# FFN phase: source of the low-part accumulate DMAs, PSUM home of one Strassen-type product, placement of the second norm's scale, and event positions

A Trainium2 kernel in Tile, reviewed for correctness before it was run.

## The reference

~~~python
import math
import jax
import jax.numpy as jnp
from jax import lax
import numpy as np
D_MODEL = 1024
BATCH = 1
SEQ = 512
DEPTH = 1
DEC_BATCH = 8
DEC_SEQ = 16
PAST_LEN = 512
CHUNK = 64
LEFT_CHUNKS = 8
ATTN_REACH = LEFT_CHUNKS * CHUNK
D_SSM = D_MODEL // 2
D_ATTN = D_MODEL // 2
HEAD_DIM = 64
N_HEADS = D_ATTN // HEAD_DIM
MAX_REL = 128
N_REL = 2 * MAX_REL + 1
SSM_GROUP = 16
N_GROUPS = D_SSM // SSM_GROUP
SSM_STATE = 64
DT_MIN = 0.001
DT_MAX = 0.1
D_FF = ((8 * D_MODEL // 3 + 255) // 256) * 256
CONV_W = 3
D_IN = D_SSM + 3 * D_ATTN + 2 * D_MODEL
RMS_EPS = 1e-6
MASK_VALUE = -1e30
kernel_name = 'hybrid_s5_chunk_attn_convglu_stream_step'
def rms_norm(x, g):
    xf = x.astype(jnp.float32)
    y = xf * lax.rsqrt(jnp.mean(xf * xf, axis=-1, keepdims=True) + RMS_EPS)
    return (y * g.astype(jnp.float32)).astype(x.dtype)
def _linear_combine(left, right):
    a1, b1 = left
    a2, b2 = right
    return a1 * a2, a2 * b1 + b2
def s5_mixer(u, s0_re, s0_im, lam_re, lam_im, log_dt, b_re, b_im, c_re, c_im, d_skip):
    n, t, _ = u.shape
    f32 = jnp.float32
    uf = u.astype(f32).reshape(n, t, N_GROUPS, SSM_GROUP)
    lam = lax.complex(lam_re.astype(f32), lam_im.astype(f32))
    dt = jnp.exp(log_dt.astype(f32))[:, None]
    lam_bar = jnp.exp(lam * dt)
    b_mat = lax.complex(b_re.astype(f32), b_im.astype(f32))
    b_bar = ((lam_bar - 1.0) / lam)[..., None] * b_mat
    bu = jnp.einsum('ntgh,gph->ntgp', uf, b_bar)
    s0 = lax.complex(s0_re.astype(f32), s0_im.astype(f32))
    bu = bu.at[:, 0].add(lam_bar * s0)
    a = jnp.broadcast_to(lam_bar, (1, t) + lam_bar.shape)
    _, s = lax.associative_scan(_linear_combine, (a, bu), axis=1)
    c_mat = lax.complex(c_re.astype(f32), c_im.astype(f32))
    y = jnp.einsum('ntgp,ghp->ntgh', s, c_mat).real + d_skip.astype(f32) * uf
    s_last = s[:, -1]
    return y.reshape(n, t, D_SSM).astype(u.dtype), jnp.real(s_last), jnp.imag(s_last)
def rel_bias(table, q_off, k_off):
    rel = jnp.clip(q_off[:, None] - k_off[None, :], -MAX_REL, MAX_REL) + MAX_REL
    return table[:, rel].astype(jnp.float32)
def chunk_band_attention_prompt(q, k, v, table):
    n, s, h, dh = q.shape
    nc = s // CHUNK
    pad = LEFT_CHUNKS * CHUNK
    band = pad + CHUNK
    kp = jnp.pad(k, ((0, 0), (pad, 0), (0, 0), (0, 0)))
    vp = jnp.pad(v, ((0, 0), (pad, 0), (0, 0), (0, 0)))
    w = jnp.arange(band)
    bias = rel_bias(table, jnp.arange(CHUNK), w - pad)
    scale = HEAD_DIM ** -0.5
    def one_chunk(c):
        start = c * CHUNK
        qc = lax.dynamic_slice_in_dim(q, start, CHUNK, axis=1)
        kb = lax.dynamic_slice_in_dim(kp, start, band, axis=1)
        vb = lax.dynamic_slice_in_dim(vp, start, band, axis=1)
        sc = jnp.einsum('nihd,nkhd->nhik', qc, kb).astype(jnp.float32) * scale + bias
        valid = (start - pad + w) >= 0
        sc = jnp.where(valid, sc, MASK_VALUE)
        p = jax.nn.softmax(sc, axis=-1).astype(v.dtype)
        return jnp.einsum('nhik,nkhd->nihd', p, vb)
    out = lax.map(one_chunk, jnp.arange(nc))
    return out.transpose(1, 0, 2, 3, 4).reshape(n, s, h * dh)
def chunk_attention_sample(q, k, v, cache_k, cache_v, table):
    n, t, h, dh = q.shape
    w = cache_k.shape[1]
    kk = jnp.concatenate([cache_k.astype(k.dtype), k], axis=1)
    vv = jnp.concatenate([cache_v.astype(v.dtype), v], axis=1)
    k_off = jnp.concatenate([jnp.arange(w) - w, jnp.arange(t)])
    bias = rel_bias(table, jnp.arange(t), k_off)
    sc = jnp.einsum('nihd,nkhd->nhik', q, kk).astype(jnp.float32) * (HEAD_DIM ** -0.5) + bias
    p = jax.nn.softmax(sc, axis=-1).astype(v.dtype)
    return jnp.einsum('nhik,nkhd->nihd', p, vv).reshape(n, t, h * dh)
def causal_depthwise_conv(a, hist, taps, bias):
    t = a.shape[1]
    hp = jnp.concatenate([hist.astype(a.dtype), a], axis=1)
    y = bias
    for j in range(CONV_W):
        y = y + taps[j] * hp[:, j:j + t]
    return y, hp[:, hp.shape[1] - (CONV_W - 1):]
def hybrid_layer(x, ssm_re0, ssm_im0, past_k, past_v, conv_hist, p):
    n, t, _ = x.shape
    xn = rms_norm(x, p['g_mix'])
    z = xn @ p['w_in']
    cuts = [D_SSM, D_SSM + D_ATTN, D_SSM + 2 * D_ATTN, D_SSM + 3 * D_ATTN,
            D_SSM + 3 * D_ATTN + D_MODEL]
    u, q, k, v, g_ssm, g_att = jnp.split(z, cuts, axis=-1)
    y_ssm, s_re, s_im = s5_mixer(u, ssm_re0, ssm_im0, p['lam_re'], p['lam_im'], p['log_dt'],
                                 p['b_re'], p['b_im'], p['c_re'], p['c_im'], p['d'])
    gl = jax.nn.gelu(y_ssm) @ p['w_ssm_glu']
    br_ssm = gl[..., :D_MODEL] * jax.nn.sigmoid(gl[..., D_MODEL:])
    q = q.reshape(n, t, N_HEADS, HEAD_DIM)
    k = k.reshape(n, t, N_HEADS, HEAD_DIM)
    v = v.reshape(n, t, N_HEADS, HEAD_DIM)
    if past_k is None:
        att = chunk_band_attention_prompt(q, k, v, p['rel_bias'])
        keep = min(ATTN_REACH, t)
        new_k, new_v = k[:, t - keep:], v[:, t - keep:]
    else:
        att = chunk_attention_sample(q, k, v, past_k, past_v, p['rel_bias'])
        new_k, new_v = k, v
    br_att = att @ p['w_attn_up']
    mix = jax.nn.sigmoid(g_ssm) * br_ssm + jax.nn.sigmoid(g_att) * br_att
    h = x + mix @ p['w_o']
    hn = rms_norm(h, p['g_ffn'])
    up = hn @ p['w_up']
    a, b = jnp.split(up, [D_FF], axis=-1)
    c, new_conv = causal_depthwise_conv(a, conv_hist, p['conv_w'], p['conv_b'])
    out = h + (jax.nn.gelu(c) * b) @ p['w_down']
    return out, s_re, s_im, new_k, new_v, new_conv
def setup_inputs(seed: int = 0) -> dict:
    key = jax.random.key(seed)
    ks = jax.random.split(key, 32)
    f32 = jnp.float32
    def nrm(k, shape, s):
        return s * jax.random.normal(k, shape, f32)
    w_att = min(ATTN_REACH, PAST_LEN)
    n_idx = jnp.arange(SSM_STATE, dtype=f32)
    gp = (DEPTH, N_GROUPS, SSM_STATE)
    return {
        'x_prompt': nrm(ks[0], (BATCH, SEQ, D_MODEL), 1.0),
        'x_sample': nrm(ks[1], (DEC_BATCH, DEC_SEQ, D_MODEL), 1.0),
        'state_ssm_re': nrm(ks[2], (DEPTH, DEC_BATCH, N_GROUPS, SSM_STATE), 0.1),
        'state_ssm_im': nrm(ks[3], (DEPTH, DEC_BATCH, N_GROUPS, SSM_STATE), 0.1),
        'cache_attn_k': nrm(ks[4], (DEPTH, DEC_BATCH, w_att, N_HEADS, HEAD_DIM), 1.0),
        'cache_attn_v': nrm(ks[5], (DEPTH, DEC_BATCH, w_att, N_HEADS, HEAD_DIM), 1.0),
        'cache_conv': nrm(ks[6], (DEPTH, DEC_BATCH, CONV_W - 1, D_FF), 1.0),
        'g_mix': 1.0 + nrm(ks[7], (DEPTH, D_MODEL), 0.02),
        'w_in': nrm(ks[8], (DEPTH, D_MODEL, D_IN), D_MODEL ** -0.5),
        'ssm_lambda_re': -0.5 + nrm(ks[9], gp, 0.01),
        'ssm_lambda_im': math.pi * n_idx + nrm(ks[10], gp, 0.01),
        'ssm_log_dt': jax.random.uniform(ks[11], (DEPTH, N_GROUPS), dtype=f32,
                                         minval=math.log(DT_MIN), maxval=math.log(DT_MAX)),
        'ssm_b_re': nrm(ks[12], (DEPTH, N_GROUPS, SSM_STATE, SSM_GROUP), (2 * SSM_GROUP) ** -0.5),
        'ssm_b_im': nrm(ks[13], (DEPTH, N_GROUPS, SSM_STATE, SSM_GROUP), (2 * SSM_GROUP) ** -0.5),
        'ssm_c_re': nrm(ks[14], (DEPTH, N_GROUPS, SSM_GROUP, SSM_STATE), SSM_STATE ** -0.5),
        'ssm_c_im': nrm(ks[15], (DEPTH, N_GROUPS, SSM_GROUP, SSM_STATE), SSM_STATE ** -0.5),
        'ssm_d': nrm(ks[16], (DEPTH, N_GROUPS, SSM_GROUP), 1.0),
        'w_ssm_glu': nrm(ks[17], (DEPTH, D_SSM, 2 * D_MODEL), D_SSM ** -0.5),
        'attn_rel_bias': nrm(ks[18], (DEPTH, N_HEADS, N_REL), 0.1),
        'w_attn_up': nrm(ks[19], (DEPTH, D_ATTN, D_MODEL), D_ATTN ** -0.5),
        'w_o': nrm(ks[20], (DEPTH, D_MODEL, D_MODEL), D_MODEL ** -0.5),
        'g_ffn': 1.0 + nrm(ks[21], (DEPTH, D_MODEL), 0.02),
        'w_up': nrm(ks[22], (DEPTH, D_MODEL, 2 * D_FF), D_MODEL ** -0.5),
        'conv_w': nrm(ks[23], (DEPTH, CONV_W, D_FF), CONV_W ** -0.5),
        'conv_b': nrm(ks[24], (DEPTH, D_FF), 0.02),
        'w_down': nrm(ks[25], (DEPTH, D_FF, D_MODEL), D_FF ** -0.5),
        'g_final': 1.0 + nrm(ks[26], (D_MODEL,), 0.02),
    }
def reference(x_prompt, x_sample, state_ssm_re, state_ssm_im, cache_attn_k, cache_attn_v, cache_conv,
              g_mix, w_in, ssm_lambda_re, ssm_lambda_im, ssm_log_dt, ssm_b_re, ssm_b_im,
              ssm_c_re, ssm_c_im, ssm_d, w_ssm_glu, attn_rel_bias, w_attn_up, w_o,
              g_ffn, w_up, conv_w, conv_b, w_down, g_final):
    hp, hs = x_prompt, x_sample
    nb = x_prompt.shape[0]
    p_re, p_im, p_k, p_v, p_c = [], [], [], [], []
    s_re, s_im, s_k, s_v, s_c = [], [], [], [], []
    for l in range(DEPTH):
        prm = {
            'g_mix': g_mix[l], 'w_in': w_in[l],
            'lam_re': ssm_lambda_re[l], 'lam_im': ssm_lambda_im[l], 'log_dt': ssm_log_dt[l],
            'b_re': ssm_b_re[l], 'b_im': ssm_b_im[l], 'c_re': ssm_c_re[l], 'c_im': ssm_c_im[l],
            'd': ssm_d[l], 'w_ssm_glu': w_ssm_glu[l], 'rel_bias': attn_rel_bias[l],
            'w_attn_up': w_attn_up[l], 'w_o': w_o[l], 'g_ffn': g_ffn[l], 'w_up': w_up[l],
            'conv_w': conv_w[l], 'conv_b': conv_b[l], 'w_down': w_down[l],
        }
        zero_state = jnp.zeros((nb, N_GROUPS, SSM_STATE), jnp.float32)
        zero_conv = jnp.zeros((nb, CONV_W - 1, D_FF), x_prompt.dtype)
        hp, a_re, a_im, a_k, a_v, a_c = hybrid_layer(hp, zero_state, zero_state, None, None, zero_conv, prm)
        hs, b_re, b_im, b_k, b_v, b_c = hybrid_layer(hs, state_ssm_re[l], state_ssm_im[l],
                                                     cache_attn_k[l], cache_attn_v[l], cache_conv[l], prm)
        p_re.append(a_re); p_im.append(a_im); p_k.append(a_k); p_v.append(a_v); p_c.append(a_c)
        s_re.append(b_re); s_im.append(b_im); s_k.append(b_k); s_v.append(b_v); s_c.append(b_c)
    y_prompt = rms_norm(hp, g_final)
    y_sample = rms_norm(hs, g_final)
    new_ssm_re_prompt = jnp.stack(p_re)
    new_ssm_im_prompt = jnp.stack(p_im)
    new_k_prompt = jnp.stack(p_k)
    new_v_prompt = jnp.stack(p_v)
    new_conv_prompt = jnp.stack(p_c)
    new_ssm_re_sample = jnp.stack(s_re)
    new_ssm_im_sample = jnp.stack(s_im)
    new_k_sample = jnp.stack(s_k)
    new_v_sample = jnp.stack(s_v)
    new_conv_sample = jnp.stack(s_c)
    return (y_prompt, y_sample, new_ssm_re_prompt, new_ssm_im_prompt, new_k_prompt, new_v_prompt,
            new_conv_prompt, new_ssm_re_sample, new_ssm_im_sample, new_k_sample, new_v_sample,
            new_conv_sample)
_drawn_inputs = setup_inputs
def setup_inputs(seed=0):
    import zlib
    import numpy as np
    out = dict(_drawn_inputs(seed))
    spreads = {}
    factors = {'g_mix': 2.779,
     'ssm_lambda_re': 4.058,
     'ssm_c_re': 2.797,
     'ssm_c_im': 2.737,
     'attn_rel_bias': 8.0,
     'g_ffn': 2.741,
     'conv_b': 5.265,
     'g_final': 2.793}
    for name, (base, spread) in spreads.items():
        noise = np.random.default_rng([zlib.crc32(name.encode()), seed]).standard_normal(out[name].shape)
        drawn = base * np.exp(spread * noise) if base else spread * noise
        out[name] = jnp.asarray(drawn.astype(out[name].dtype))
    for name, factor in factors.items():
        out[name] = (out[name] * factor).astype(out[name].dtype)
    return out
~~~

## The kernel before

This version passed the check below.

Parts that the change does not touch are left out, as marked.

~~~python
import numpy as np
import concourse.bass as bass
import concourse.bacc as bacc
import concourse.tile as tile
from concourse import mybir
from concourse.bass_utils import run_bass_kernel_spmd
from contextlib import ExitStack
F32 = mybir.dt.float32
F32R = mybir.dt.float32r
I32 = mybir.dt.int32
AF = mybir.ActivationFunctionType
OP = mybir.AluOpType
PSUM = bass.MemoryType.PSUM
DRAM = bass.MemoryType.DRAM
T, NS, TS = 640, 8, 16
HT = 320
D, DFF = 1024, 2816
KD, KF = 8, 22
NC_ = 80
NEG = -1e30
EPS = 1e-6
MAGIC = 12582912.0
PARTS = (2, 4, 4, 4, 4, 4)
SEG_A = 384
U_U, U_V, U_K, U_Q, U_GS, U_GA = 0, 4, 8, 12, 16, 24
U_GLU, U_UP, U_O, U_F = 32, 40, 44, 52
U_D = [U_F + 44]
for _n in PARTS:
    U_D.append(U_D[-1] + _n)
N_UNITS = U_D[-1]
O_ORDER = (0, 4, 1, 5, 2, 6, 3, 7)
C_GM, C_GF, C_GO, C_CW, C_CB = 0, 8, 16, 24, 90
N_VEC = 112
def body(nc, tc, d, ctx):
    E = ctx.enter_context
    const = E(tc.tile_pool(name="const", bufs=1))
    wp = E(tc.tile_pool(name="wp", bufs=2))
    heap = E(tc.tile_pool(name="heap", bufs=40))
    psb = E(tc.tile_pool(name="psb", bufs=2, space=PSUM))
    pss = E(tc.tile_pool(name="pss", bufs=1, space=PSUM))
    dram = E(tc.tile_pool(name="dram", bufs=1, space=DRAM))
    E(tc.manual_schedule())
    V, A, G, PE, S = nc.vector, nc.scalar, nc.gpsimd, nc.tensor, nc.sync
# ... lines 44 to 47 left out
    def ht(dt=F32, w=T):
        return heap.tile([128, w], dt, tag="T", name=nm("h"))
    def bigps():
        return psb.tile([128, 2, 512], F32, tag="big", name=nm("pb"))
    def smps(tag):
        return pss.tile([128, 512], F32, tag=tag, name=nm(tag))
# ... lines 54 to 57 left out
    ident = const.tile([128, 128], F32, name="ident")
    ones = const.tile([128, 128], F32, name="ones")
    vec = const.tile([128, N_VEC], F32, name="vec")
    hist = const.tile([128, KF, NS, 2], F32, name="hist")
    RS = const.tile([128, T], F32, name="RS")
    rst = const.tile([128, 32], F32, name="rst")
    eps = const.tile([128, 1], F32, name="eps")
# ... lines 65 to 74 left out
    def load(u):
        if u < U_F:
            raws[u] = wp.tile([128, 1024], F32, tag="wr", bufs=3, name=nm("wr"))
            S.dma_start(raws[u], d["w"][u])
    def split_hi(u):
        if u < U_F:
            hi = wp.tile([128, 1024], F32R, tag="wh", name=nm("wh"))
            lo = wp.tile([128, 1024], F32R, tag="wl", name=nm("wl"))
# ... lines 83 to 107 left out
    def tick():
# ... lines 109 to 117 left out
        clock[0] += 1
    def slot(u, segs):
        later(0, lambda: load(u + 3))
        later(0, lambda: split_hi(u + 1))
        later(2, lambda: split_lo(u + 1))
        for s in segs:
            tick()
            s()
    def split_into(dst, src, scale, d_hi, d_lo):
        hi, lo = dst
        def f_hi():
# ... lines 129 to 139 left out
    def pair(pool=None):
        if pool is None:
            return (ht(F32R), ht(F32R))
        return tuple(pool.tile([128, T], F32R, tag="ce", name=nm("ce"), bufs=4) for _ in range(2))
    def stat_steps(pool, accs, out, col, n, tags):
        p1 = smps(tags[0])
        v = pool.tile([128, 5], F32, tag="sv", name=nm("sv"), bufs=2)
        psums = []
        r = pool.tile([128, 5], F32, tag="sr", name=nm("sr"), bufs=2)
# ... lines 149 to 174 left out
    usc = [dram.tile([128, 8 * NC_], F32, name=f"us{f}") for f in range(4)]
    ysc = [dram.tile([128, 8 * NC_], F32, name=f"ys{f}") for f in range(4)]
# ... lines 177 to 206 left out
    def s5():
        st = ExitStack()
        sp = st.enter_context(tc.tile_pool(name="ssm", bufs=1))
# ... lines 210 to 212 left out
        def small(n=16, dt=F32):
            return sp.tile([128, n], dt, name=nm("sm"))
        lam = sp.tile([128, 3, 16], F32, name="lam")
        bm, cm = (sp.tile([128, 2, 16, 16], F32, tag="bc", name=n, bufs=2) for n in ("bm", "cm"))
        SV = sp.tile([128, 2, 16, 89], F32, name="SV")
# ... lines 218 to 292 left out
        PW = sp.tile([128, 2, 9, 16], F32, name="PW")
# ... lines 294 to 298 left out
        tq = sp.tile([128, 4, 16], F32, name="tq")
# ... lines 300 to 311 left out
        PR = sp.tile([128, 2, 16, 8], F32, name="PR")
        PF = sp.tile([128, 2, 16, 8], F32, name="PF")
        L4 = sp.tile([128, 4, 2, 2, 16], F32, name="L4")
# ... lines 315 to 334 left out
        Bc = sp.tile([128, 2, 16], F32, name="Bc")
# ... lines 336 to 356 left out
        bb = sp.tile([128, 2, 16, 16], F32, tag="bb", name="bb")
        tb = sp.tile([128, 512], F32, tag="tb", name=nm("tb"))
# ... lines 359 to 371 left out
        def w1_ops(q):
            del ops[:]
            w1 = sp.tile([128, 2, 4, 8, 16], F32, tag="w", name=nm("w1"), bufs=3)
            tb = sp.tile([128, 512], F32, tag="tb", name=nm("tb"))
# ... lines 376 to 382 left out
        def tr(q, c):
            if c == 0:
                wts[q] = sp.tile([128, 2, 4, 128], F32, tag="wt", name=nm("wt"), bufs=2)
# ... lines 386 to 420 left out
        cs = [sp.tile([128, 32, 16], F32, tag="bc", name=nm("cs"), bufs=2) for _ in range(2)]
        for c in range(2):
            S.dma_start(cs[c], d["cs"][:, c])
        PB = sp.tile([128, 2, 4, 2, 4, 8], F32, tag="bb", name="PB")
# ... lines 425 to 436 left out
        def shift(q):
            ks = sp.tile([128, 8, 8, 16], F32, tag="ks", name=nm("ks"), bufs=2)
# ... lines 439 to 443 left out
        def kt(q):
            k = sp.tile([128, 8, 8, 16], F32, tag="wt", name=nm("KT"), bufs=2)
            A.activation(k.rearrange("p g j h -> p j g h"), kts[q], AF.Copy)
            kts[q] = k.rearrange("p g j h -> p g (j h)")
        def w2_ops(q):
            del ops[:]
            w2 = sp.tile([128, 8, 8, 16], F32, tag="w", name=nm("w2"), bufs=3)
            for g2 in range(2):
                tb = sp.tile([128, 512], F32, tag="tb", name=nm("tb"))
# ... lines 453 to 540 left out
    def stacks(hp):
        if hp > 3:
            return []
        k, q = (qk[0].tile([128, 2, 512], F32R, tag=t, name=nm(t), bufs=2) for t in ("ks", "qs"))
        kl = ht(F32R, 512).rearrange("p (a b) -> p a b", a=1)
        st_[hp] = (k, q)
        def hi(dst, src):
            for h2 in range(2):
                s = half(h2)
                A.activation(dst[s, h2, :], src[s, 0:512], AF.Copy)
        def lo(dst, src, h):
            for h2 in range(2):
                s = half(h2)
# ... lines 554 to 560 left out
    def attention():
        st = ExitStack()
        ap_ = st.enter_context(tc.tile_pool(name="attn", bufs=2))
# ... lines 564 to 576 left out
        ql = ap_.tile([128, 2, 512], F32R, name="ql", bufs=1)
# ... lines 578 to 583 left out
        def tiles():
            sb = ap_.tile([128, T], F32, tag="e", name=nm("sb"), bufs=4)
            mx = ap_.tile([128, 8], F32, tag="mx", name=nm("mx"), bufs=6)
# ... lines 587 to 591 left out
        def load_pb(h):
            if h < 8:
                pbs[h] = ap_.tile([128, 512], F32, tag="pb", name=nm("pb"))
                S.dma_start(pbs[h], d["pbias"][h])
        def prompt(t0, h, t):
# ... lines 597 to 614 left out
            def b():
# ... lines 616 to 619 left out
                m["eT"] = ap_.tile([128, 512], F32, tag="eT", name=nm("eT"), bufs=3)
# ... lines 621 to 637 left out
        def load_kv(hp, g4):
            if g4 == 0:
                sbs[hp] = ap_.tile([128, 576], F32, tag="sbias", name=nm("sbias"), bufs=1)
                S.dma_start(sbs[hp], d["sbias"][hp])
            kc, vc = [], []
            for i in range(2):
                k = ap_.tile([128, 2, 512], F32, tag="kc", name=nm("kc"), bufs=3)
                S.dma_start(k, d["kc"][hp, g4, :, 2 * i:2 * i + 2])
                kc.append(k)
            for i in range(2):
                v = ap_.tile([128, 2, 4, 128], F32, tag="vc", name=nm("vc"), bufs=3)
# ... lines 649 to 651 left out
        def sample(t0, hp, g4):
# ... lines 653 to 655 left out
            def a():
                kc = kvs[hp, g4][0]
                sc, sx = smps("sS"), smps("sX")
                for n in range(4):
                    PE.matmul(sc[32 * n:32 * n + 32, :], QB[:, hp, 4 * g4 + n].rearrange("p a b -> p (a b)"),
                              kc[n // 2][:, n % 2, :], start=True, stop=True, tile_position=(0, 32 * n))
                mm(sx[:, 0:64], QB[:, hp, 4 * g4:4 * g4 + 4].rearrange("p n a b -> p (n a b)"),
                   kT[hp][:, cols], True, True)
                sb, mx = tiles()
                V.tensor_tensor_reduce(sb[:, 0:512], sc, sbs[hp][:, 0:512], 1.0, -3.0e38,
# ... lines 666 to 669 left out
            def b():
                e, sx = m["e"], m["sx"]
                V.reciprocal(m["mx"][:, 4:5], m["mx"][:, 3:4])
                pt = smps("sT")
                for k in range(4):
                    PE.transpose(pt[:, k * 128:k * 128 + 128], e[:, k * 128:k * 128 + 128], ident)
                PE.transpose(sx[0:64, 64:192], e[:, 512:576], ident)
                m["eT"] = ap_.tile([128, 512], F32, tag="eT", name=nm("eT"), bufs=3)
                evac(m["eT"], pt)
                m["eN"] = ap_.tile([128, 128], F32, tag="eN", name=nm("eN"), bufs=1)
                V.tensor_copy(m["eN"][gs, :], sx[0:64, 64:192])
            def c():
# ... lines 682 to 691 left out
                m["on"] = ap_.tile([128, 128], F32, tag="on", name=nm("on"), bufs=1)
                V.tensor_scalar(m["on"], sx[:, 192:320], m["mx"][:, 4:5], None, op0=OP.mult)
            def e_():
                sx = m["sx"]
                PE.transpose(sx[:, 320:448], m["on"], ident)
                for h2 in range(2):
                    s = slice(64 * h2, 64 * h2 + 64)
                    evac(att[hp][s, cols].rearrange("p (n i) -> p n i", n=4),
                         sx[s, 320:448].rearrange("p (n a i) -> p n a i", n=4, a=2)[:, :, h2, :])
            at(t0, a)
# ... lines 702 to 707 left out
        QB = ap_.tile([128, 4, NS, 2, TS], F32, name="QB", bufs=1)
        G.memset(QB, 0.0)
        for hp in range(4):
            for h2 in range(2):
                s = slice(64 * h2, 64 * h2 + 64)
                V.tensor_copy(QB[s, hp, :, h2, :], qT[hp][s, 512:640].rearrange("p (n i) -> p n i", n=8))
            if hp == 0:
# ... lines 715 to 718 left out
        for hp in range(4):
            for t in range(4):
                ms = []
                for h2 in range(2):
# ... lines 723 to 725 left out
                    t0 += 3
                    if t == 1 and h2 == 1:
                        at(t0, lambda hp=hp: nxt.__setitem__(0, stacks(hp + 1)))
                        for j in range(4):
                            at(t0 + (1, 3, 5, 7)[j], lambda j=j: nxt[0] and nxt[0][j]())
                prompt_pv(t0 - 3 + 12, hp, t, ms)
                if t == 3 and hp < 3:
                    at(t0, lambda hp=hp: q_low(hp + 1))
                if t % 2:
# ... lines 735 to 740 left out
        def load_y():
            if len(ys) < 4:
                y = ap_.tile([128, T], F32, tag="e", name=nm("y"), bufs=4)
                S.dma_start(y.rearrange("p (j c) -> p j c", j=8), shuffled(ysc[len(ys)]))
                ys.append(y)
        for t in range(t0 + 15):
# ... lines 747 to 752 left out
        for f in range(4):
            pv, sv = scan_order(ys[f])
            g = ap_.tile([128, T], F32, tag="e", name=nm("g"), bufs=4)
# ... lines 756 to 758 left out
            A.activation(p[0], g, AF.Copy)
            V.tensor_tensor(p[1], g, p[0].bitcast(F32), op=OP.subtract)
            yh.append(p)
            load_y()
# ... lines 763 to 765 left out
    def side_work():
        qk[0] = qctx.enter_context(tc.tile_pool(name="qk", bufs=1))
# ... lines 768 to 773 left out
    xin = xctx.enter_context(tc.tile_pool(name="xin", bufs=1))
    acc = xin.tile([128, T], F32, name="acc")
    A.activation(rst[:, 0:8], ones[:, 0:8], AF.Sqrt)
    xs = [xin.tile([128, T], F32, name=f"x{k}") for k in range(KD)]
    for u in range(2):
        raws[u] = wp.tile([128, 1024], F32, tag="wr", bufs=3, name=nm("wr"))
    c0, c1, c2 = slice(0, 128), slice(128, 512), slice(512, 1024)
    def load_cols(u, c):
        S.dma_start(raws[u][:, c], d["w"][u, :, c])
# ... lines 783 to 796 left out
    for u in range(2):
        pairs[u] = (wp.tile([128, 1024], F32R, tag="wh", name=nm("wh")),
                    wp.tile([128, 1024], F32R, tag="wl", name=nm("wl")))
    def split_cols(u, c):
        A.activation(pairs[u][0][:, c], raws[u][:, c], AF.Copy)
        V.tensor_tensor(pairs[u][1][:, c], raws[u][:, c], pairs[u][0][:, c].bitcast(F32), op=OP.subtract)
    def split_x(k, parts=(slice(0, T),)):
        g = vcol(C_GM + k)
        h, l = pair()
        for s in parts:
            A.activation(h[:, s], xs[k][:, s], AF.Copy, scale=g)
            V.scalar_tensor_tensor(l[:, s], xs[k][:, s], g, h[:, s].bitcast(F32), op0=OP.mult, op1=OP.subtract)
        xh.append((h, l))
    def square(k):
        q = xin.tile([128, T], F32, tag="q" + "ap"[k % 2], name=nm("q"), bufs=2)
        A.activation(q if k else acc, xs[k], AF.Square)
        if k:
            V.tensor_tensor(acc, acc, q, op=OP.add)
    def square_h(pool, acc, src, first):
        if first:
            A.activation(acc, src, AF.Square)
        else:
            q = pool.tile([128, T], F32, tag="q", name=nm("q"), bufs=2)
            A.activation(q, src, AF.Square)
            V.tensor_tensor(acc, acc, q, op=OP.add)
    split_cols(0, c0)
    split_x(0, (slice(0, HT), slice(HT, T)))
    split_cols(1, c0)
    split_cols(0, c1)
    ps01 = [bigps(), bigps()]
    for k in range(KD):
        if k:
# ... lines 829 to 847 left out
    split_lo(2)
    st = stat_steps(xin, [acc], RS, 0, 5, ("sS", "sT", "sS"))
    st[0]()
    later(1, st[1])
# ... lines 852 to 854 left out
    def proj(u, acts, evac, ps=None):
        ps = ps or bigps()
        slot(u, [lambda k=k: mm3(ps, u, k, acts[k], k == 0, k == KD - 1) for k in range(KD)])
        later(0, lambda: evac(ps))
    proj(2, xh, lambda ps: u_evac(2, ps), (smps("sP"), smps("sX")))
    xctx.close()
    side[0] = side_work()
    proj(3, xh, lambda ps: u_evac(3, ps))
    def v_units():
        vt_.extend(ht(F32, 512) for _ in range(5))
        b0, b1 = bigps(), bigps()
        banks = [b0[:, 0], b0[:, 1], b1[:, 0], b1[:, 1], smps("sX")]
        def seg(j, t, i):
            hi, lo = (z[:, i * 512:(i + 1) * 512] for z in pairs[U_V + j])
            k = 2 * j + i
            s = slice(t * 128, t * 128 + 128)
            mm(banks[t], xh[k][0][:, s], hi, k == 0, False)
            mm(banks[t], xh[k][0][:, s], lo, False, False)
            mm(banks[t], xh[k][1][:, s], hi, False, k == KD - 1)
            if k == KD - 1 and t in (1, 3, 4):
                def ev():
                    for t_ in ((0, 1), (2, 3), (4,))[t // 2]:
                        A.activation(vt_[t_], banks[t_], AF.Copy, scale=rst[:, t_:t_ + 1])
                        G.dma_start(d["o_v"][t_], vt_[t_])
                later(0, ev)
        for j in range(4):
            slot(U_V + j, [lambda t=t, i=i: seg(j, t, i) for t in range(5) for i in range(2)])
    def qk_evac(f, ps, dst, scale):
        o = ht()
        if scale is None:
            V.tensor_tensor(two(o), ps[:, :, :HT], two(RS), op=OP.mult)
            G.dma_start(d["o_k"][f], o)
        else:
            V.scalar_tensor_tensor(two(o), ps[:, :, :HT], scale, two(RS), op0=OP.mult, op1=OP.mult)
        dst.append(o)
    v_units()
# ... lines 891 to 895 left out
    def gate_evac(ps):
        o = ht()
        V.tensor_tensor(two(o), ps[:, :, :HT], two(RS), op=OP.mult)
        gates.append(o)
    for i in range(16):
        proj(U_GS + i, xh, gate_evac)
    n = 0
    while side[0] is not None:
        n += 1
        if next(side[0], "end") == "end":
# ... lines 906 to 908 left out
    mp = mctx.enter_context(tc.tile_pool(name="mix", bufs=2))
    def sigmoid(t):
        A.activation(t, t, AF.Sigmoid)
    def glu(i):
        pa, pb = bigps(), bigps()
        def ev_b():
            s = mp.tile([128, T], F32, tag="sB", name=nm("sB"))
            A.activation(two(s), pb[:, :, :HT], AF.Sigmoid)
            later(2, lambda: V.tensor_tensor(gates[i], gates[i], s, op=OP.mult))
        def seg(k):
            if k < 4:
                mm3(pa, U_GLU + i, k, yh[k], k == 0, k == 3)
            else:
                mm3(pb, U_GLU + i, k, yh[k - 4], k == 4, k == 7)
        later(2, lambda: sigmoid(gates[i]))
# ... lines 924 to 937 left out
    def up(u):
        pp = [bigps(), bigps()]
        def ev(j):
            i = 2 * u + j
# ... lines 942 to 955 left out
    h2 = xctx2.enter_context(tc.tile_pool(name="heap2", bufs=1))
    wf = xctx2.enter_context(tc.tile_pool(name="wf", bufs=2))
    fp = xctx2.enter_context(tc.tile_pool(name="ffn", bufs=1))
    h_, X = [None] * 8, [None] * 4
    xr = {}
    NA = 2 + 512 + NS * 18
    L = NA - 2
    tmp = fp.tile([128, NA + L + 2 * T], F32, name="tmp")
    a_t, c_t = tmp[:, 0:NA], tmp[:, NA:NA + L]
    g_t, b_t = tmp[:, NA + L:NA + L + T], tmp[:, NA + L + T:NA + L + 2 * T]
    u2 = fp.tile([128, HT], F32, name="u2")
    RM = fp.tile([128, T], F32, name="RM")
    oc = fp.tile([128, KF, 18], F32, name="oc")
    asm = a_t[:, 514:NA].rearrange("p (n s) -> p n s", n=NS)
    lo_, hi_ = slice(0, HT), slice(HT, T)
    u3 = g_t[:, lo_]
    def load_x(j):
        if j < 8:
            i = O_ORDER[j]
            xr[i] = ht() if j < 6 else (g_t, b_t)[j - 6]
            S.dma_start(xr[i], d["x"][i])
    def mid():
        return h2.tile([128, T], F32, tag="m", name=nm("m"), bufs=4)
    def sq(i):
        if i == 0:
            A.activation(RM, h_[i], AF.Square)
        else:
            q = c_t[:, 0:T] if i in (3, 7) else ht()
            A.activation(q, h_[i], AF.Square)
            V.tensor_tensor(RM, RM, q, op=OP.add)
    mids = {}
    def half_parts(p, src, s, d_lo):
        A.activation(p[0][:, s], src, AF.Copy)
        later(d_lo, lambda: V.tensor_tensor(p[1][:, s], src, p[0][:, s].bitcast(F32), op=OP.subtract))
        return p[0][:, s], p[1][:, s]
    def sums_1(k):
        B1, t13 = mid(), mid()
        mids[k] = B1, t13
        A.activation(B1, h_[k], AF.Copy, scale=vcol(C_GF + k))
        b = ht(F32R)
        p = (ht(F32R), ht(F32R))
        A.activation(b[:, lo_], B1[:, lo_], AF.Copy)
        V.tensor_tensor(t13[:, lo_], B1[:, lo_], B1[:, hi_], op=OP.subtract)
        later(1, lambda: V.tensor_tensor(b[:, hi_], B1[:, lo_], b[:, lo_].bitcast(F32), op=OP.subtract))
        X[k] = {"B11": (b[:, lo_], b[:, hi_]), "t1": half_parts(p, t13[:, lo_], lo_, 1), "p": p}
    def sums_2(k):
# ... lines 1002 to 1004 left out
        e, w = (ht(F32R), ht(F32R)), (ht(F32R), ht(F32R))
        A.activation(B2, h_[k + 4], AF.Copy, scale=vcol(C_GF + k + 4))
        V.tensor_tensor(t13[:, hi_], B2[:, hi_], B1[:, hi_], op=OP.subtract)
        V.scalar_tensor_tensor(t24[:, lo_], t13[:, lo_], -1.0, B2[:, hi_], op0=OP.mult, op1=OP.subtract)
        V.tensor_tensor(t24[:, hi_], t24[:, lo_], B2[:, lo_], op=OP.add)
        x["t3"] = half_parts(p, t13[:, hi_], hi_, 1)
# ... lines 1011 to 1013 left out
    def o_evac(j, ps):
        i = O_ORDER[j]
        h = h2.tile([128, T], F32, tag="h", name=nm("h"), bufs=8)
        V.tensor_tensor(two(h), ps[:, :, :HT], two(xr[i]), op=OP.add)
        load_x(j + 2)
        h_[i] = h
        if i < 4:
            sums_1(i)
        else:
            sums_2(i - 4)
        later(4, lambda: sq(i))
    load_x(0)
    load_x(1)
    def o_proj(j):
        ps = bigps()
        slot(U_O + j, [lambda k=k: mm3(ps, U_O + j, k, mixh[k], k == 0, k == 7) for k in range(8)])
        later(0, lambda: o_evac(j, ps))
    def norm2():
        v, r = rst[:, 24:29], rst[:, 16:21]
        y, q, rm = rst[:, 0:5], rst[:, 8:13], rst[:, 16:21]
        p1 = bigps()[:, 0]
        def s0():
            for t in range(5):
                mm(p1[:, 2 * t:2 * t + 2], RM[:, t * 128:t * 128 + 128], ones[:, 0:2], True, True)
            A.activation(r, p1[:, 0:10:2], AF.Sqrt, scale=1.0 / D, bias=eps)
            V.tensor_scalar(v, p1[:, 0:10:2], -0.5 / D, -0.5 * EPS, op0=OP.mult, op1=OP.add)
        def s1():
# ... lines 1041 to 1046 left out
        def s2(c, out):
            p2 = bigps()
            for t in range(5):
                mm(p2[:, t // 4, (t % 4) * 128:(t % 4) * 128 + 128],
                   rst[:, c + t:c + t + 1].to_broadcast([128, 128]), ident, True, True)
            A.activation(out[:, 0:512], p2[:, 0], AF.Copy)
            A.activation(out[:, 512:640], p2[:, 1, 0:128], AF.Copy)
        return s0, s1, lambda: s2(0, RS), lambda: s2(16, RM)
    c0 = clock[0] + 64
    segs = []
    def at(pos, fn):
        events.setdefault(c0 + pos, []).append(fn)
    def c_sample(c):
        return bass.AP(tensor=c.tensor, offset=c.offset + 514, ap=[c.ap[0], [18, NS], [1, TS]])
    R = {}
    ops = {}
    held = {}
    def load_raw(key, u, cols=slice(0, 1024)):
        if key in (("1", 0), ("2", 0)):
            R[key] = tmp[:, 1024 * (key[0] == "2"):][:, 0:1024]
            S.dma_start(R[key], d["w"][u])
            return
        n = cols.stop - cols.start
        R[key] = wp.tile([128, 1024], F32, tag="wr", bufs=3, name=nm("wr"))[:, 0:n]
        S.dma_start(R[key], d["w"][u, :, cols])
    RING = {"w": (wp, "wh", "wl", 1024, 2), "f": (wf, "fh", "fl", 1024, 2)}
    def parts(ring, key, src, again=None):
        if ring == "m":
            t = [mid().bitcast(F32R)[:, 0:512] for _ in range(4)]
            for i in range(2):
                A.activation(t[2 + i], src[:, 512 * i:512 * i + 512], AF.Copy, scale=-1.0)
                A.activation(t[i], src[:, 512 * i:512 * i + 512], AF.Copy)
                G.dma_start(t[2 + i], src[:, 512 * i:512 * i + 512], accum_op=OP.add)
            ops[key] = [(t[0], t[2]), (t[1], t[3])]
            return
        pool, th, tl, width, bufs = RING[ring]
        n = src.shape[-1]
        hi, lo = (pool.tile([128, width], F32R, tag=t, name=nm(t), bufs=bufs)[:, 0:n] for t in (th, tl))
        A.activation(lo, src, AF.Copy, scale=-1.0)
        A.activation(hi, src, AF.Copy)
        G.dma_start(lo, src if again is None else again, accum_op=OP.add)
        ops[key] = [(hi[:, c:c + 512], lo[:, c:c + 512]) for c in range(0, n, 512)]
    def parts_g(f):
        src = R["2", f][:, 512:1024]
        hi, lo = (wf.tile([128, 512], F32R, tag=t, name=nm(t), bufs=1) for t in ("gh", "gl"))
        A.activation(hi, src, AF.Copy)
        ops["g", f] = [(hi, lo)]
    def parts_g_lo(f):
        (hi, lo), = ops["g", f]
        V.tensor_tensor(lo, R["2", f][:, 512:1024], hi.bitcast(F32), op=OP.subtract)
    ssum = {}
    def sums_a(f):
        t = fp.tile([128, 1024], F32, tag="sa", name=nm("s"), bufs=1)
# ... lines 1100 to 1102 left out
    def sums_b(f):
        t = fp.tile([128, 1024], F32, tag="sb", name=nm("s"), bufs=1)
        V.tensor_tensor(t[:, 0:512], R["1", f][:, 0:512], R["2", f][:, 0:512], op=OP.add)
        V.tensor_tensor(t[:, 512:1024], ssum["s", f][:, 512:1024], R["1", f][:, 512:1024], op=OP.add)
        ssum["t", f] = t
    HOME = {"A11": ("a", 0), "A12": ("a", 1), "s1": ("s", 0), "s2": ("s", 1), "s3": ("t", 0), "s4": ("t", 1),
            "A22": ("g", 0)}
    PRODUCTS = (("A11", "B11", "sS"), ("s1", "t1", "sP"), ("s2", "t2", "sT"), ("A12", "B21", "sS"),
                ("s3", "t3", "sX"), ("A22", "t4", "sT"), ("s4", "B22", "sX"))
    def up_seg(f, n, half):
        w, x, b = PRODUCTS[n]
        if half == 0:
            held[b] = smps(b)
        ps = held[b][:, :HT]
        kind, part = HOME[w]
        hi, lo = ops[kind, f][part]
        for k in (2 * half, 2 * half + 1):
            xh_, xl_ = X[k][x]
            c = slice(128 * k, 128 * k + 128)
            mm(ps, hi[:, c], xh_, k == 0, False)
            mm(ps, hi[:, c], xl_, False, False)
            mm(ps, lo[:, c], xh_, False, k == 3)
    def b_(n):
        return held[n][:, :HT]
    at(0, lambda: G.memset(a_t[:, 0:2], 0.0))
    def gate(f):
        G.tensor_copy(asm[:, :, 0:2], hist[:, f])
        V.tensor_tensor(u3, b_("sT"), u3, op=OP.subtract)
        V.tensor_tensor(a_t[:, 2:514], g_t[:, 0:512], RS[:, 0:512], op=OP.mult)
        V.tensor_tensor(asm[:, :, 2:18], g_t[:, 512:640].rearrange("p (n i) -> p n i", n=NS),
                        RS[:, 512:640].rearrange("p (n i) -> p n i", n=NS), op=OP.mult)
    def conv(f, j):
        if j == 0:
            G.tensor_copy(oc[:, f, 0:2], a_t[:, 512:514])
            G.tensor_copy(oc[:, f, 2:18].rearrange("p (n s) -> p n s", n=NS), asm[:, :, 16:18])
            V.tensor_scalar(c_t, a_t[:, 0:L], vcol(C_CW + 3 * f), vcol(C_CB + f), op0=OP.mult, op1=OP.add)
        else:
            V.scalar_tensor_tensor(c_t, a_t[:, j:L + j], vcol(C_CW + 3 * f + j), c_t, op0=OP.mult, op1=OP.add)
    def gelu():
        A.activation(g_t[:, 0:512], c_t[:, 0:512], AF.Gelu_apprx_tanh)
        A.activation(g_t[:, 512:640].rearrange("p (n i) -> p n i", n=NS), c_sample(c_t), AF.Gelu_apprx_tanh)
    cs = {}
    def product(f, j):
        if j < 3:
            cs[f] = (ht(F32R), ht(F32R))
        else:
            cs[f] = tuple(h2.tile([128, T], F32R, tag="m", name=nm("m"), bufs=4) for _ in range(2))
        V.tensor_tensor(g_t, g_t, b_t, op=OP.mult)
        A.activation(cs[f][0], g_t, AF.Copy)
    def product_lo(f):
        V.tensor_tensor(cs[f][1], g_t, cs[f][0].bitcast(F32), op=OP.subtract)
    downs = {}
    def block(key, n):
        c = 128 * (n % 4)
        return [t[:, c:c + 128] for t in ops[key][n // 4]]
    def down_seg(i, key, o, k, n, pair_):
        if k == 0:
            downs[i] = bigps()
        z = block(key, o * n + k)
        ps = downs[i]
        hs = (lo_, hi_)
        xh_, xl_ = cs[pair_]
        for h in range(2):
            mm(ps[:, h, :HT], z[0], xh_[:, hs[h]], k == 0, False)
        for h in range(2):
            mm(ps[:, h, :HT], z[0], xl_[:, hs[h]], False, False)
        for h in range(2):
            mm(ps[:, h, :HT], z[1], xh_[:, hs[h]], False, k == n - 1)
    def down_evac(i):
        V.tensor_tensor(two(h_[i]), downs[i][:, :, :HT], two(h_[i]), op=OP.add)
    def prep(f, q, qp):
        if f == 0:
            p = (-61, -59, -46, -44, (-42, "f"), (-36, "f"), (-8, "w"), -30, -28)
        elif f == 1:
            p = (-29, -21, -12, 8, (6, "m"), (3, "w"), (10, "f"), 12, 13)
        elif f == 2:
            p = (5, 7, 15, 20, (17, "f"), (14, "w"), (22, "m"), 26, 28)
        elif f == 3:
            p = (24, 30, 35, 37, (37, "f"), (36, "w"), (42, "f"), 40, 42)
        else:
            e = q - qp > 18
            p = (qp - 4, qp - 2, qp + 4, qp + 6, (qp + 6, "f"), (qp + 8, "w"), (qp + (17 if e else 14), "f"),
                 qp + 12, qp + (17 if e else 13))
        u = U_F + 2 * f
        at(p[0], lambda: load_raw(("1", f), u))
        at(p[1], lambda: load_raw(("2", f), u + 1))
        at(p[2], lambda: sums_a(f))
        at(p[3], lambda: sums_b(f))
        at(p[4][0], lambda: parts(p[4][1], ("s", f), ssum["s", f]))
        at(p[5][0], lambda: parts(p[5][1], ("a", f), R["1", f], d["w"][u]))
        at(p[6][0], lambda: parts(p[6][1], ("t", f), ssum["t", f]))
        at(p[7], lambda: parts_g(f))
        at(p[8], lambda: parts_g_lo(f))
    f0, prev, qp = 0, None, 0
    for p, nf in enumerate(PARTS):
        for j in range(nf):
            f = f0 + j
            q = len(segs)
            prep(f, q, qp)
            qp = q
            order = [(n, half) for n in range(7) for half in range(2)]
            if f == 0:
                order = [(n, half) for half in range(2) for n in (0, 1, 2, 4)] + [(n, half) for n in (3, 5, 6)
                                                                                  for half in range(2)]
            for n, half in order:
                segs.append(lambda f=f, n=n, half=half: up_seg(f, n, half))
            if f == 0:
                at(5, lambda: A.activation(b_t[:, lo_], b_("sS"), AF.Copy))
                at(7, lambda: V.tensor_tensor(u2, b_("sT"), b_t[:, lo_], op=OP.add))
                at(10, lambda: V.tensor_tensor(b_t[:, lo_], b_("sS"), b_t[:, lo_], op=OP.add))
                m = 8
            else:
                at(q + 2, lambda: A.activation(u2, b_("sS"), AF.Copy))
                at(q + 8, lambda: V.tensor_tensor(b_t[:, lo_], b_("sS"), u2, op=OP.add))
                at(q + 8, lambda: V.tensor_tensor(u2, b_("sT"), u2, op=OP.add))
                m = q + 10
            at(m, lambda: V.tensor_tensor(u3, b_("sX"), u2, op=OP.add))
            at(m, lambda: V.scalar_tensor_tensor(g_t[:, hi_], b_("sP"), -1.0, u3, op0=OP.mult,
                                                 op1=OP.subtract))
            at(m, lambda: V.tensor_tensor(u2, b_("sP"), u2, op=OP.add))
            e = q + 2 * (f == 0)
            at(e + 12, lambda f=f: gate(f))
            for t in range(3):
                at(e + 13 + t, lambda f=f, t=t: conv(f, t))
            at(q + 14, lambda: V.tensor_tensor(b_t[:, hi_], b_("sX"), u2, op=OP.add))
            at(e + 16, gelu)
            at(e + 17, lambda f=f, j=j: product(f, j))
            at(e + 18, lambda f=f: product_lo(f))
            if prev is not None:
                pf, pn = prev
                per = 8 // nf
                w = per * pn * 128
                u = U_D[p - 1] + (j * w) // 1024
                cols = slice((j * w) % 1024, (j * w) % 1024 + w)
                at(q - 7 if f > 2 else 20, lambda f=f, u=u, cols=cols: load_raw(("d", f), u, cols))
                at(q + 1 if f > 2 else 23, lambda f=f, u=u, cols=cols: parts("w", ("d", f), R["d", f],
                                                                             d["w"][u, :, cols]))
                for o in range(per):
                    i = j * per + o
                    for k in range(pn):
                        segs.append(lambda i=i, f=f, o=o, k=k, pn=pn, pf=pf: down_seg(i, ("d", f), o, k, pn, pf + k))
                    at(len(segs), lambda i=i: down_evac(i))
        prev = (f0, nf)
        f0 += nf
    for j, fn in enumerate(norm2()):
        at((9, 10, 13, 15)[j], fn)
    for i in range(8):
        at((20, 26, 34, 40, 48, 54, 62, 68)[i], lambda i=i: V.tensor_tensor(h_[i], h_[i], RM, op=OP.mult))
    q = len(segs)
    pf, pn = prev
    tail = {}
    for n, (lp, pr, ring) in enumerate(((q - 24, q - 14, "w"), (q - 22, q - 13, "f"), (q - 14, q - 6, "f"),
                                        (q - 8, q + 1, "w"))):
        at(lp, lambda n=n: load_raw(("x", n), U_D[-2] + n))
        at(pr, lambda n=n, ring=ring: parts(ring, ("x", n), R["x", n], d["w"][U_D[-2] + n]))
        for o in range(2):
            tail[2 * n + o] = (("x", n), o)
    for j in range(8):
        o_proj(j)
    for sfn in segs:
        tick()
        sfn()
    segs = ((0, SEG_A), (SEG_A, T))
    accs = [ht(), ht()]
    last = [ht(), ht()]
    def fin_evac(sg, i, ps):
        a, b = segs[sg]
        hs = h_[i][:, a:b]
        V.tensor_tensor(hs, ps, hs, op=OP.add)
        def sq():
            if i == 0:
                A.activation(accs[sg][:, 0:b - a], hs, AF.Square)
            elif i == 7:
                A.activation(last[sg][:, 0:b - a], hs, AF.Square)
            else:
                q = ht()
                A.activation(q[:, 0:b - a], hs, AF.Square)
                V.tensor_tensor(accs[sg][:, 0:b - a], accs[sg][:, 0:b - a], q[:, 0:b - a], op=OP.add)
        (later if sg == 0 else now)(1, sq)
    def now(n, fn):
        fn()
    def fin_out(sg, i, rs):
        a, b = segs[sg]
        o = ht()
        V.scalar_tensor_tensor(o[:, 0:b - a], h_[i][:, a:b], vcol(C_GO + i), rs, op0=OP.mult, op1=OP.mult)
        (S if i % 2 == 0 or sg == 0 else nc.scalar).dma_start(d["o_y"][i, :, a:b], o[:, 0:b - a])
    def fin_stat(sg):
        a, e = segs[sg]
        n, t0 = (e - a) // 128, a // 128
        p1 = smps("sS")
        v, r, w = rst[:, 24:24 + n], rst[:, 16:16 + n], rst[:, 20:20 + n]
        y, ys = rst[:, 13:13 + n], rst[:, 27:27 + n]
        def s0():
# ... lines 1296 to 1298 left out
            V.tensor_tensor(w, p1[:, 0:2 * n:2], rst[:, 8 + t0:8 + t0 + n], op=OP.mult)
            A.activation(r, w, AF.Sqrt, scale=1.0 / D, bias=eps)
            V.tensor_scalar(v, w, -0.5 / D, -0.5 * EPS, op0=OP.mult, op1=OP.add)
        def s1():
# ... lines 1303 to 1307 left out
        def s2():
            p2 = smps("sT" if sg == 0 else "sX")
            for t in range(n):
                mm(p2[:, t * 128:t * 128 + 128], rst[:, 27 + t:28 + t].to_broadcast([128, 128]), ident, True, True)
            if sg == 0:
                A.activation(RS[:, a:e], p2[:, 0:e - a], AF.Copy)
            return p2
        return s0, s1, s2
    cur = {}
    def fin_mm(sg, b):
        i, k = divmod(b, pn)
        if k == 0:
            cur[i] = bigps()
        a, e = segs[sg]
        ps = cur[i][:, 0, 0:e - a]
        key, o = tail[i]
        hi, lo = block(key, o * pn + k)
        ch, cl = cs[pf + k]
        mm(ps, hi, ch[:, a:e], k == 0, False)
        mm(ps, hi, cl[:, a:e], False, False)
        mm(ps, lo, ch[:, a:e], False, k == pn - 1)
        if k == pn - 1:
            later(0, lambda: fin_evac(sg, i, ps))
            if i == 7:
                st = fin_stat(sg)
                if sg == 0:
                    for j, f in enumerate(st):
                        later(4 + 2 * j, f)
                    for j in range(8):
                        later(10 + 2 * j, lambda j=j: fin_out(0, j, RS[:, a:e]))
                else:
                    fin.extend(st)
    fin = []
# ... lines 1341 to 1362 left out
def layout(i):
# ... lines 1364 to 1383 left out
    f0 = 0
    for n in PARTS:
        un.append(_units(c(db[:, f0:f0 + n]).reshape(-1, 128, 128)))
        f0 += n
# ... lines 1388 to 1401 left out
    cp = [i["ssm_c_" + n][0].transpose(0, 2, 1).reshape(4, 4, 2, 64, 16).transpose(3, 0, 2, 1, 4)
          for n in ("re", "im")]
    o["cs"] = c(np.stack([np.stack(cp), np.stack(cp[::-1])], 2).reshape(128, 2, 32, 16))
    dd = np.zeros((8, 16, 32, 16), np.float32)
    ar = np.arange(16)
# ... lines 1407 to 1428 left out
OUTS = {"o_y": (8, 128, T), "o_k": (4, 128, T), "o_v": (5, 128, 512), "o_s": (128, 2, 16, 9), "o_c": (128, KF, 18)}
def build(arrays):
    nc = bacc.Bacc("TRN2", target_bir_lowering=False, num_devices=1)
    d = {}
    for name, a in arrays.items():
        d[name] = nc.dram_tensor("in_" + name, a.shape, mybir.dt.from_np(a.dtype), kind="ExternalInput").ap()
    for name, s in OUTS.items():
        d[name] = nc.dram_tensor(name, s, F32, kind="ExternalOutput").ap()
# ... lines 1437 to 1460 left out
~~~

## The change

The low halves of the split weights are now built by an accumulate DMA that reads the raw tile already in SBUF, so the weights are not fetched from DRAM a second time. For f of 3, 4 and 5 the split of `R["1", f]` runs in two column halves so that the first half's DMA starts earlier. The A22 product of the first two feature blocks moves to the large PSUM pool, which is nearly idle there, so it need not wait for `sT` to be drained. The gated products of the first six blocks are scaled by `RS` directly, so the multiplications of `h_` by `RM` can move out of the busy opening stretch to the evacuations of the third part.

~~~diff
--- before.py
+++ after.py
@@ -1069,9 +1069,9 @@
         n = cols.stop - cols.start
         R[key] = wp.tile([128, 1024], F32, tag="wr", bufs=3, name=nm("wr"))[:, 0:n]
         S.dma_start(R[key], d["w"][u, :, cols])
     RING = {"w": (wp, "wh", "wl", 1024, 2), "f": (wf, "fh", "fl", 1024, 2)}
-    def parts(ring, key, src, again=None):
+    def parts(ring, key, src, cuts=1):
         if ring == "m":
             t = [mid().bitcast(F32R)[:, 0:512] for _ in range(4)]
             for i in range(2):
                 A.activation(t[2 + i], src[:, 512 * i:512 * i + 512], AF.Copy, scale=-1.0)
@@ -1081,11 +1081,12 @@
             return
         pool, th, tl, width, bufs = RING[ring]
         n = src.shape[-1]
         hi, lo = (pool.tile([128, width], F32R, tag=t, name=nm(t), bufs=bufs)[:, 0:n] for t in (th, tl))
-        A.activation(lo, src, AF.Copy, scale=-1.0)
-        A.activation(hi, src, AF.Copy)
-        G.dma_start(lo, src if again is None else again, accum_op=OP.add)
+        for c in (slice(i, i + n // cuts) for i in range(0, n, n // cuts)):
+            A.activation(lo[:, c], src[:, c], AF.Copy, scale=-1.0)
+            A.activation(hi[:, c], src[:, c], AF.Copy)
+            G.dma_start(lo[:, c], src[:, c], accum_op=OP.add)
         ops[key] = [(hi[:, c:c + 512], lo[:, c:c + 512]) for c in range(0, n, 512)]
     def parts_g(f):
         src = R["2", f][:, 512:1024]
         hi, lo = (wf.tile([128, 512], F32R, tag=t, name=nm(t), bufs=1) for t in ("gh", "gl"))
@@ -1111,9 +1112,9 @@
                 ("s3", "t3", "sX"), ("A22", "t4", "sT"), ("s4", "B22", "sX"))
     def up_seg(f, n, half):
         w, x, b = PRODUCTS[n]
         if half == 0:
-            held[b] = smps(b)
+            held[b] = bigps()[:, 0] if w == "A22" and f < 2 else smps(b)
         ps = held[b][:, :HT]
         kind, part = HOME[w]
         hi, lo = ops[kind, f][part]
         for k in (2 * half, 2 * half + 1):
@@ -1140,18 +1141,26 @@
             V.scalar_tensor_tensor(c_t, a_t[:, j:L + j], vcol(C_CW + 3 * f + j), c_t, op0=OP.mult, op1=OP.add)
     def gelu():
         A.activation(g_t[:, 0:512], c_t[:, 0:512], AF.Gelu_apprx_tanh)
         A.activation(g_t[:, 512:640].rearrange("p (n i) -> p n i", n=NS), c_sample(c_t), AF.Gelu_apprx_tanh)
+    EARLY = sum(PARTS[:2])
     cs = {}
     def product(f, j):
         if j < 3:
             cs[f] = (ht(F32R), ht(F32R))
         else:
             cs[f] = tuple(h2.tile([128, T], F32R, tag="m", name=nm("m"), bufs=4) for _ in range(2))
         V.tensor_tensor(g_t, g_t, b_t, op=OP.mult)
+        if f < EARLY:
+            V.tensor_tensor(g_t, g_t, RS, op=OP.mult)
+        if 1 < f < EARLY:
+            A.activation(cs[f][1], g_t, AF.Copy, scale=-1.0)
         A.activation(cs[f][0], g_t, AF.Copy)
+        if 1 < f < EARLY:
+            G.dma_start(cs[f][1], g_t, accum_op=OP.add)
     def product_lo(f):
-        V.tensor_tensor(cs[f][1], g_t, cs[f][0].bitcast(F32), op=OP.subtract)
+        if not 1 < f < EARLY:
+            V.tensor_tensor(cs[f][1], g_t, cs[f][0].bitcast(F32), op=OP.subtract)
     downs = {}
     def block(key, n):
         c = 128 * (n % 4)
         return [t[:, c:c + 128] for t in ops[key][n // 4]]
@@ -1171,26 +1180,26 @@
     def down_evac(i):
         V.tensor_tensor(two(h_[i]), downs[i][:, :, :HT], two(h_[i]), op=OP.add)
     def prep(f, q, qp):
         if f == 0:
-            p = (-61, -59, -46, -44, (-42, "f"), (-36, "f"), (-8, "w"), -30, -28)
+            p = (-61, -59, -50, -44, (-44, "f"), (-54, "f"), (-8, "w"), -30, -28)
         elif f == 1:
             p = (-29, -21, -12, 8, (6, "m"), (3, "w"), (10, "f"), 12, 13)
         elif f == 2:
             p = (5, 7, 15, 20, (17, "f"), (14, "w"), (22, "m"), 26, 28)
         elif f == 3:
-            p = (24, 30, 35, 37, (37, "f"), (36, "w"), (42, "f"), 40, 42)
+            p = (24, 30, 35, 38, (38, "f"), (36, "w"), (42, "f"), 40, 42)
         else:
             e = q - qp > 18
-            p = (qp - 4, qp - 2, qp + 4, qp + 6, (qp + 6, "f"), (qp + 8, "w"), (qp + (17 if e else 14), "f"),
+            p = (qp - 3, qp - 2, qp + 4, qp + 6, (qp + 6, "f"), (qp + 8, "w"), (qp + (17 if e else 14), "f"),
                  qp + 12, qp + (17 if e else 13))
         u = U_F + 2 * f
         at(p[0], lambda: load_raw(("1", f), u))
         at(p[1], lambda: load_raw(("2", f), u + 1))
         at(p[2], lambda: sums_a(f))
         at(p[3], lambda: sums_b(f))
         at(p[4][0], lambda: parts(p[4][1], ("s", f), ssum["s", f]))
-        at(p[5][0], lambda: parts(p[5][1], ("a", f), R["1", f], d["w"][u]))
+        at(p[5][0], lambda: parts(p[5][1], ("a", f), R["1", f], 2 if 2 < f < 6 else 1))
         at(p[6][0], lambda: parts(p[6][1], ("t", f), ssum["t", f]))
         at(p[7], lambda: parts_g(f))
         at(p[8], lambda: parts_g_lo(f))
     f0, prev, qp = 0, None, 0
@@ -1225,37 +1234,36 @@
             for t in range(3):
                 at(e + 13 + t, lambda f=f, t=t: conv(f, t))
             at(q + 14, lambda: V.tensor_tensor(b_t[:, hi_], b_("sX"), u2, op=OP.add))
             at(e + 16, gelu)
-            at(e + 17, lambda f=f, j=j: product(f, j))
-            at(e + 18, lambda f=f: product_lo(f))
+            at(e + 18, lambda f=f, j=j: product(f, j))
+            at(e + 20, lambda f=f: product_lo(f))
             if prev is not None:
                 pf, pn = prev
                 per = 8 // nf
                 w = per * pn * 128
                 u = U_D[p - 1] + (j * w) // 1024
                 cols = slice((j * w) % 1024, (j * w) % 1024 + w)
                 at(q - 7 if f > 2 else 20, lambda f=f, u=u, cols=cols: load_raw(("d", f), u, cols))
-                at(q + 1 if f > 2 else 23, lambda f=f, u=u, cols=cols: parts("w", ("d", f), R["d", f],
-                                                                             d["w"][u, :, cols]))
+                at(q + 1 if f > 2 else 23, lambda f=f, u=u, cols=cols: parts("w", ("d", f), R["d", f]))
                 for o in range(per):
                     i = j * per + o
                     for k in range(pn):
                         segs.append(lambda i=i, f=f, o=o, k=k, pn=pn, pf=pf: down_seg(i, ("d", f), o, k, pn, pf + k))
                     at(len(segs), lambda i=i: down_evac(i))
+                    if p == 2:
+                        at(len(segs) + 3, lambda i=i: V.tensor_tensor(h_[i], h_[i], RM, op=OP.mult))
         prev = (f0, nf)
         f0 += nf
     for j, fn in enumerate(norm2()):
         at((9, 10, 13, 15)[j], fn)
-    for i in range(8):
-        at((20, 26, 34, 40, 48, 54, 62, 68)[i], lambda i=i: V.tensor_tensor(h_[i], h_[i], RM, op=OP.mult))
     q = len(segs)
     pf, pn = prev
     tail = {}
     for n, (lp, pr, ring) in enumerate(((q - 24, q - 14, "w"), (q - 22, q - 13, "f"), (q - 14, q - 6, "f"),
                                         (q - 8, q + 1, "w"))):
         at(lp, lambda n=n: load_raw(("x", n), U_D[-2] + n))
-        at(pr, lambda n=n, ring=ring: parts(ring, ("x", n), R["x", n], d["w"][U_D[-2] + n]))
+        at(pr, lambda n=n, ring=ring: parts(ring, ("x", n), R["x", n]))
         for o in range(2):
             tail[2 * n + o] = (("x", n), o)
     for j in range(8):
         o_proj(j)
~~~

## The check

The check is the build for the chip, then a run in the instruction-level simulator with its race detector on. The run must end, and the outputs must be finite and agree with the reference within bounds. The ways it can end:

A. it passes
B. a data race: two accesses to the same memory (SBUF, PSUM or DRAM) that nothing orders, a PSUM bank conflict among them
C. a semaphore race: a wait that different increments can meet, or an increment or clear that is not ordered with a wait and can change what the wait sees
D. deadlock or hang: instructions wait on each other for ever, whether the build finds the cycle, the simulator stops, or the run times out
E. NaN or inf turns up in an output or on the way
F. wrong values: finite, but they differ from the reference by more than the check allows
G. a read of memory that was never written or still holds another tile's data, or an access out of bounds
H. the build refuses the kernel: no space, an operand or instruction that the hardware rules do not allow, or a check of the builder such as low-precision accumulation
I. the chip stops the program with an error

## The review, before the run

Positions below count ticks from `c0`; the eight `o_proj` slots fill -64 to -1. The blocks start at q = 0, 14, 28, 46, 64, 82, 100, 122 and so on.

**Raw ring `wr`, 3 slots.** This is the main risk, because `G.dma_start(lo[:, c], src[:, c], accum_op=OP.add)` makes a gpsimd DMA one more reader of each raw tile that is passed to `parts`.
- Loads run R1,1 at -29, R2,1 at -21, R1,2 at 5, R2,2 at 7, d2 at 20, R1,3 at 24, R2,3 at 30, d3 at 39, R1,4 at 43 and R2,4 at 44.
- R2,2 at 7 is the only load found that must wait for a reader issued later. It needs R1,1, which `sums_b(1)` reads at 8 and the `("a",1)` DMA reads at 3.
- `sums_b(1)` and that DMA depend on earlier loads and earlier work of the other queues, and on nothing on the sync queue behind R2,2. There is no cycle, and the wait existed before.
- Every other load finds a slot whose readers were issued earlier. R1,4 at 43 can take R1,3 (last read 38), and R1,5 at 61 can take R1,4 (last read 54). d7 at 115 can take d6 (101). The tail loads also pass.

**Rings `f` and `w`, 2 slots each.** `a0` now goes first at -54, then `s0` at -44. `t1` at 10 can follow `a0`, whose last matmul is segment 9. `s2` at 17 comes after the last read of `s0`, at 6. `s3` at 38 and `t3` at 42 follow segments 27 and 33. The `w` positions are unchanged.

**Block 0 in `tmp`.** `R["1",0]` is columns 0:1024, loaded at -61 and read at -54, -50 and -44. `R["2",0]` is last read at -28, before `load_x(6)` writes `g_t` near -24. At -44, `sums_b` and `parts` both follow `sums_a` at -50. Safe.

**PSUM.** `bigps` has two slots of two banks.
- First writes run `p1` at 9, A22 of f=0 at 10, the two `norm2` broadcasts at 13 and 15, A22 of f=1 at 24, and `downs[0]` at 42.
- The broadcast at 13 takes `p1`'s slot. By 15, `gate(0)` at 14 has been issued for the A22 tile.
- `gate(1)` reads at 26, before 42.
- `held["sT"]` points at the big tile only between segment 10 and 18, and between 24 and 32. The `u2` reads at 7 and 22 still see the small tile. Only `:HT` is read, and all of it was written.

**`g_t`, `b_t`, `cs`.**
- `product` at e+18 and `product_lo` at e+20 give 20 and 22 for f=0, where `b_t` is rewritten at 22 and `g_t` at 24. For f=1 they give 32 and 34 against 36 and 38.
- For f of 2 to 5 the DMA reads `g_t` while the next writer is DVE at the next block's q+10; Tile orders that.
- `cs[5]` is issued at 100 and first needed at 117.
- Heap use peaks at 28 `X` tiles plus 12, which is 40, as before. The last `product_lo` falls two ticks before the segments end.

**Scaling.** `EARLY` is 6, so parts 0 and 1 are scaled by `RS`. Their sums reach `h_` during p=1 and p=2. `if p == 2` then multiplies each `h_[i]` by `RM` three ticks after its evacuation, before p=3 adds unscaled terms. The result is RM·(h + early terms) + later terms, the same as before. `RS` and `RM` are written at 13 and 15, and `RM` is not visibly reused.

**Low parts.** ACT writes the rounded -x, then the DMA adds x, the form already used for `ssum` from SBUF. A dtype-casting, accumulating DMA must be issued from gpsimd, by the Trainium skill's page "DMA: Bandwidth & Descriptors", and these are. The two cuts cover disjoint columns, 0:512 and 512:1024.

The place that deserves the least trust is the R2,2 load at 7, which waits on later work and now on a gpsimd DMA too. The PSUM swap comes next.

A 86%, B 3%, C 1%, D 5%, E 0.5%, F 2%, G 1%, H 1%, I 0.5%.

Forecast: A

## The result

The version passed the check. It also gave the right result on a Trainium2 chip.

## Which parts matter

Each of these was run through the same check:

- the change without its part at lines 1151 to 1175 (from `A.activation(cs[f][0], g_t, AF.Copy)`) of the kernel before: gave wrong values ("output 0 (1, 512, 1024): relative error 2.855e-01 (under 2e-2 is asked for); farthest at (0, 364, 117): 2.546670436859131 for -1.6741288900375366 / output 1 (8, 16, 1024): relative error 2.733e-01 (under 2e-2 is asked for); farthest at (2, 9, 428): -3.1199777126312256 for 1.4040385484695435 / output 2 (1, 1, 32, 64): relative error 2.307e-06 (under 2e-2 is asked for); farthest at (0, 0, 11, 62): -0.02485479786992073 for -0.024855995550751686")

## Why

The version passed the check and gave the right result on a chip. One run with a part left out exists. The other places below rest on reading, plus the pass of the whole.

**Scale bookkeeping.** In the kernel before, `h_` was multiplied by `RM` early and every down product was added unscaled. Now the first two parts are added while `h_` does not yet carry `RM`. So `if f < EARLY:` multiplies `g_t` by `RS`, and `EARLY = sum(PARTS[:2])` is 6.

Products of f 0 to 5 are evacuated during p = 1 and p = 2. During p = 2, `at(len(segs) + 3, ...)` multiplies each `h_[i]` by `RM` after its evacuation. For i = 0 these fall at 118 and 121, and the next evacuation of `h_[0]`, in p = 3, is at 206. The sum is RM·(h + RS·early) + later, which equals the old RM·h + early + later if RM·RS is 1. The lines that compute the two are left out, but the old kernel's correctness already required that relation.

The left-out run decides here. Without the part at lines 1151 to 1175 the outputs were wrong, with relative error 2.855e-01 in output 0 and 2.733e-01 in output 1, while output 2, the SSM state upstream of the FFN, stayed at 2.307e-06. Early terms then pick up `RM` with no `RS` to cancel it. The part also holds the accumulate for `cs[f][1]`, the guard in `product_lo` and the f = 0 positions. Without those the code falls back to the old subtraction and old positions, so the missing `RS` is the reading that fits. An `EARLY` one part off would break it the same way (not run).

**Low parts from SBUF.** `A.activation(lo[:, c], src[:, c], AF.Copy, scale=-1.0)` writes the negated rounded value, and the DMA on the same columns adds `src`. Both touch the same tile, so Tile orders them. With `cuts` of 2 the columns are 0:512 and 512:1024, disjoint. The old kernel already used this form for `ssum`, where `again` was None.

The cost is at least one more reader of each `wr` tile that is passed to `parts`. R2 of f = 2, loaded at 7, takes the slot of R1 of f = 1, whose last readers are the `("a", 1)` parts at 3 and `sums_b(1)` at 8. None of those waits on that load. The old kernel had the same load and `sums_b` positions.

**Ring `f`.** `a0` now comes at -54, before `s0` at -44. `t1` at 10 and `s2` at 17 take the slots of `s0`, last read in segment 6, and of `a0`, last read in segment 9. Giving `t1` a position ahead of the last read of `s0` would put its first write before a reader still to come (not run).

**A22 in `bigps`.** The order of first writes is `p1` at 9, A22 of f = 0 at 10, broadcasts at 13 and 15, A22 of f = 1 at 24, `downs[0]` at 42. `gate(0)` at 14 drains the first A22 before the broadcast at 15 can take its slot; `gate(1)` at 26 drains the second. `held["sT"]` names the large tile from 10 to 18 and from 24 to 32, and the `u2` reads at 7 and 22 fall outside.

**`g_t`.** For f 2 to 5 a DMA reads it after `product`. The next writer is DVE at the next block's q + 10, ten ticks after `product` is issued; Tile adds the wait.

Not settled: the PSUM move, the two cuts and the shifted positions were not run separately, nor was the accumulate into `cs[f][1]` apart from the rest of its part.

## On a chip

A simulator pass does not by itself show that accumulating DMAs keep their order on silicon: the Trainium skill's page "DMA: Bandwidth & Descriptors" says that nothing holds the destination between an accumulate's read and its write, so the wait on an earlier DMA's completion must be there. Here ACT writes each destination first, the code leaves the waits to Tile, and the reported Trainium2 run gave the right result.

## The review in hindsight

The forecast was right. The steps that decided it were the count of the `wr` ring, with the load of R2 for f = 2 picked out as the one that waits on a reader issued later, and the order of first writes in `bigps` with `gate(0)` at 14 before the broadcast at 15.

One step is thin. The review says "The result is RM·(h + early terms) + later terms, the same as before." As written, that equals the old result only if the early terms carry `RS` and RM·RS is 1, and the review, which does say that parts 0 and 1 are scaled by `RS`, did not say that RM·RS is 1. It could have been argued from the printed lines: the old kernel multiplied `h_` by `RM`, left the `b` side unscaled and passed, so `RM` had to undo `RS`. The left-out run shows that this place carries the numbers. The review gave wrong values 2% and ranked the scaling below the ring and the PSUM swap.

## What to carry to other kernels

When a scale is moved to a later point in an accumulation, list which terms are added before the move and which after, and check that each early term carries the inverse factor: the run without that part was wrong by about 0.28 in output 0 while output 2, upstream of the FFN, was within about 2e-6. When a DMA's source changes from DRAM to an SBUF tile, count it as a new reader of that tile's slot and go through the ring's positions again. An accumulating DMA and the write that prepares its destination need an order between them; the DMA skill page asks the same between an accumulating DMA and an earlier DMA on the same bytes.
